# A change to a kernel

A Trainium2 kernel in Tile. Each change is traced through the code before it is run; then its result is given, and at the end why.

## The inputs

From the reference program:

~~~python
D_MODEL = 1024
BATCH = 1
SEQ = 256
DEPTH = 2
HGRN_HEADS = 8
HGRN_EXPAND = 128
HGRN_VDIM = 128
HGRN_KEY_WIDTH = HGRN_HEADS * HGRN_EXPAND
HGRN_VAL_WIDTH = HGRN_HEADS * HGRN_VDIM
HGRN_SCALE = HGRN_EXPAND ** -0.5
CHUNK = 64
F_MIN = 1e-6
CONV_CH = D_MODEL
CONV_K = 3
D_FF = 2816
N_EXPERTS = 8
TOP_K = 2
EPS = 1e-6
N_DENSE = (DEPTH + 1) // 2
N_MOE = DEPTH // 2
IN_SPLITS = (HGRN_KEY_WIDTH, HGRN_KEY_WIDTH, HGRN_VAL_WIDTH, HGRN_VAL_WIDTH,
             CONV_CH, CONV_CH, CONV_CH, D_MODEL, D_MODEL)
IN_WIDTH = sum(IN_SPLITS)
DEPTH_2 = 4
N_MIXERS = 3
N_HYENA = (DEPTH_2 + 2) // 3
N_ATTN = (DEPTH_2 + 1) // 3
N_POOL = DEPTH_2 // 3
HY_ORDER = 2
HY_SHORT = 3
HY_EMB = 33
HY_BANDS = (HY_EMB - 1) // 2
HY_FW = 64
HY_INNER = 2
HY_TARGET = 1e-2
HY_FAST_PCT = 0.3
HY_SLOW_PCT = 1.5
HY_MIN_DECAY = math.log(HY_TARGET) / HY_SLOW_PCT
HY_MAX_DECAY = math.log(HY_TARGET) / HY_FAST_PCT
HEAD_DIM = 64
N_HEADS = D_MODEL // HEAD_DIM
N_KV = N_HEADS // 4
WINDOW = 128
def setup_inputs(seed=0):
    out = dict(first_inputs(seed))
    for name, value in second_inputs(seed + 1).items():
        if name != "x":
            out[name + "_2"] = value
    return out
def setup_inputs(seed=0):
    import zlib
    import numpy as np
    out = dict(_drawn_inputs(seed))
    spreads = {}
    factors = {'lower_bounds': 3.55,
     'norm_mix_2': 2.992,
     'hy_b_in_2': 4.079,
     'hy_conv_b_2': 3.91,
     'hy_f_b1_2': 3.917,
     'hy_f_freq_2': 8.0,
     'at_q_gain_2': 8.0,
     'at_k_gain_2': 8.0,
     'at_sink_2': 8.0,
     'pl_b_2': 3.997,
     'pl_scale_2': 38.231,
     'norm_ffn_2': 4.029,
     'hy_b_out_2': 4.496,
     'rel_table_2': 3.459}
    for name, (base, spread) in spreads.items():
        noise = np.random.default_rng([zlib.crc32(name.encode()), seed]).standard_normal(out[name].shape)
        drawn = base * np.exp(spread * noise) if base else spread * noise
        out[name] = jnp.asarray(drawn.astype(out[name].dtype))
    for name, factor in factors.items():
        out[name] = (out[name] * factor).astype(out[name].dtype)
    return out
~~~

## The kernel

This version passes the check below. Parts that the changes do not touch are left out, as marked.

~~~python
# ... lines 1 to 5 stand in the diff
from concourse import mybir
from concourse.masks import make_identity
from concourse._compat import with_exitstack
F32 = mybir.dt.float32
F32R = mybir.dt.float32r
I32 = mybir.dt.int32
AF = mybir.ActivationFunctionType
ALU = mybir.AluOpType
AX = mybir.AxisListType
P = 128
L = 256
NT = 2
D = 1024
KB = D // P
FF = 2816
FK = FF // P
NE = 8
EPS = 1e-6
F_MIN = 1e-6
HEADS = 8
CHUNK = 64
HGRN_SCALE = 128 ** -0.5
NH = 16
NKV = 4
HD = 64
HALF = 512
NF = 2 * L
FW = 64
EMB = 33
STRIPS = [(c, min(HALF, FF - c)) for c in range(0, FF, HALF)]
VEC_ROWS = [
    ("norm_mix", 16), ("norm_ffn", 16), ("final_norm", 8), ("conv_w", 48),
    ("lower_bounds", 16), ("hgrn_norm_w", 2), ("norm_mix_2", 32), ("norm_ffn_2", 32),
# ... lines 39 to 48 left out
def shape_constants():
# ... lines 50 to 75 left out
    oh = np.zeros((32, 512), f32)
    oh[bucket[ok], np.nonzero(ok)[0]] = 1.0
    c["relhot"] = oh
    c["relmask"] = np.broadcast_to(np.where(ok, 0.0, -1e30).astype(f32), (NH, 512)).copy()
    s = np.arange(P)[:, None]
    tt = np.arange(P)[None, :]
    ms = [(s // 8 == tt // 8) & (s <= tt)]
    for h in (8, 16, 32, 64):
        ms.append((s // (2 * h) == tt // (2 * h)) & (s % (2 * h) < h) & (tt % (2 * h) >= h))
    c["lmask"] = np.stack(ms, 1).astype(np.uint8)
    pm = np.zeros((L, 4, L), np.float64)
    for g, wdw in enumerate((2, 4, 8, 16)):
        r = wdw // 2
        for q in range(L):
            a0, a1 = max(q - r, 0), min(q + r + 1, L)
            pm[a0:a1, g, q] += 1.0 / (a1 - a0)
            pm[q, g, q] -= 1.0
    c["poolm"] = pm.astype(f32)
# ... lines 94 to 98 left out
class Net:
    def __init__(self, ctx, tc, A):
        self.tc, self.nc, self.A = tc, tc.nc, A
        nc = self.nc
        self.cp = ctx.enter_context(tc.tile_pool(name="cp", bufs=1))
        self.wp = ctx.enter_context(tc.tile_pool(name="wp", bufs=1))
        self.ap = ctx.enter_context(tc.tile_pool(name="ap", bufs=1))
        self.sp = ctx.enter_context(tc.tile_pool(name="sp", bufs=1))
# ... lines 107 to 112 stand in the diff
    def big(self, shape, dt=F32):
        return self.ap.tile(shape, dt, tag="A", name=self.nm("A"), bufs=NBIG)
    def key(self, shape, dt=F32):
# ... lines 116 to 135 stand in the diff
    def setup(self):
        nc, cp, A = self.nc, self.cp, self.A
        self.ident = cp.tile([P, P], F32, name="ident")
        make_identity(nc, self.ident)
        self.xs = []
        for h in range(2):
            t = cp.tile([P, NT, HALF], F32, name=f"x{h}")
            nc.sync.dma_start(t, A["x"][0].rearrange("(n p) d -> p n d", p=P)[:, :, h * HALF:(h + 1) * HALF])
            self.xs.append(t)
        raw = self.tmp([P, VEC_N // P, P])
        nc.sync.dma_start(raw, A["vecs"].rearrange("(n p) d -> p n d", p=P))
        self.vecs = cp.tile([P, VEC_N], F32, name="vecs")
        pt = self.tbank()
# ... lines 149 to 151 left out
        self.mhalf = cp.tile([P, 32], F32, name="mhalf")
        nc.gpsimd.memset(self.mhalf, -0.5)
        self.lmask = cp.tile([P, 5, P], mybir.dt.uint8, name="lmask")
        nc.sync.dma_start(self.lmask, A["c_lmask"])
        self.scanm = cp.tile([P, L], F32, name="scanm")
        nc.sync.dma_start(self.scanm, A["c_scanm"])
    def rsqrt(self, out, ss, n, scale):
        nc = self.nc
        v = self.small(n)
        nc.gpsimd.tensor_scalar(v, ss, float(scale), EPS, op0=ALU.mult, op1=ALU.add)
        nc.gpsimd.tensor_tensor(out, v, self.mhalf[:, :n], op=ALU.pow)
    def weights(self, w, kb0, nkb, c0, ncol):
        nc = self.nc
        raw = self.ring([P, 4, HALF])
# ... lines 166 to 168 left out
        for k in range(0, nkb, 2):
            n = min(2, nkb - k)
            hi = self.wp.tile([P, 2, HALF], F32R, tag="wh", name=self.nm("wh"), bufs=NHI)
# ... lines 172 to 177 left out
    def split(self, ps, hi, lo, scale=None):
# ... lines 179 to 185 left out
    def mm3(self, out, ah, al, wh, wl, first, last):
        mm = self.nc.tensor.matmul
        mm(out, ah, wh, start=first, stop=False)
        mm(out, ah, wl, start=False, stop=False)
        mm(out, al, wh, start=False, stop=last)
    def transposed(self, src, hi, lo, kb0, scales=None):
        nc = self.nc
        n = src.shape[2] // P
        for j in range(0, n, 2):
            w = min(2, n - j)
            pt = self.tbank()
            for i in range(w):
                for tt in range(NT):
                    nc.tensor.transpose(pt[:, i * L + tt * P:i * L + (tt + 1) * P],
                                        src[:, tt, (j + i) * P:(j + i + 1) * P], self.ident)
            if scales is None:
                self.split(pt[:, :w * L].rearrange("p (k t) -> p k t", t=L),
                           hi[:, kb0 + j:kb0 + j + w, :], lo[:, kb0 + j:kb0 + j + w, :])
            else:
                for i in range(w):
                    self.split(pt[:, i * L:(i + 1) * L], hi[:, kb0 + j + i, :], lo[:, kb0 + j + i, :],
                               scales(kb0 + j + i))
    def operand(self, n=KB):
        hi = self.big([P, n, L], F32R)
        lo = self.big([P, n, L], F32R)
        return hi, lo
# ... lines 212 to 217 left out
    def rms(self, xs):
        nc = self.nc
        ss = self.small(4)
# ... lines 221 to 229 left out
    def strip(self, act, w, c0, n=HALF, nk=KB, kb_base=0):
        hi, lo = act
        pts = [self.bank() for _ in range(NT)]
        for k0 in range(0, nk, 4):
            nkb = min(4, nk - k0)
            parts = self.weights(w, k0, nkb, c0, n)
            for g in range(0, nkb, 2):
                for tt in range(NT):
                    for k in range(g, min(g + 2, nkb)):
                        kb = k0 + k
                        a, b = self.sl(hi, kb, tt), self.sl(lo, kb, tt)
                        self.mm3(pts[tt][:, :n], a, b, *parts[k], kb == 0, kb == nk - 1)
        return pts
# ... lines 243 to 247 left out
    def ffn(self, gain, w1, w3, w2):
# ... lines 249 to 262 left out
        def down(g, i):
            for h in range(2):
                po = self.strip(g, w2[8 * P * i:], h * HALF, HALF, min(8, FK - 8 * i))
# ... lines 266 to 299 left out
    def hybrid(self, layer):
        nc = self.nc
        A = self.A
# ... lines 303 to 307 left out
        C = self.key([P, HEADS, L])
        K = self.key([P, HEADS, L])
        Q = self.key([P, HEADS, L])
        V = self.key([P, NT, D])
# ... lines 312 to 320 left out
        for s in range(2):
            ps = self.strip(act, w, D + s * HALF)
            z = self.tmp([P, NT, HALF])
            for tt in range(NT):
                nc.scalar.activation(z[:, tt, :], ps[tt], AF.Copy, scale=r[:, tt:tt + 1])
            for j in (0, 2):
                pt = tpair(z, j)
                h = 4 * s + j
                nc.scalar.activation(C[:, h:h + 2, :], v2(pt), AF.Sigmoid)
                nc.scalar.activation(K[:, h:h + 2, :], v2(pt), AF.Sigmoid, scale=-1.0)
            if layer > 0:
                for h in range(4 * s, 4 * s + 4):
                    nc.vector.tensor_scalar(C[:, h, :], C[:, h, :], self.lb1[:, h:h + 1], self.lb[:, h:h + 1],
                                            op0=ALU.mult, op1=ALU.add)
                    nc.vector.tensor_scalar(K[:, h, :], K[:, h, :], self.lb1[:, h:h + 1], None, op0=ALU.mult)
            hs = C[:, 4 * s:4 * s + 4, :]
            nc.vector.tensor_scalar(hs, hs, F_MIN, None, op0=ALU.max)
        for s in range(2):
            hs = C[:, 4 * s:4 * s + 4, :]
            nc.scalar.activation(hs, hs, AF.Ln)
            for h in range(4 * s, 4 * s + 4):
                nc.vector.tensor_tensor_scan(C[:, h, :], self.scanm, C[:, h, :], 0.0, op0=ALU.mult, op1=ALU.add)
        for s in range(2):
            ps = self.strip(act, w, s * HALF)
            q = self.tmp([P, NT, HALF])
            for tt in range(NT):
                nc.scalar.activation(q[:, tt, :], ps[tt], AF.Sigmoid, scale=r[:, tt:tt + 1])
                nc.vector.scalar_tensor_tensor(q[:, tt, :], ps[tt], rq[:, tt:tt + 1], q[:, tt, :],
                                               op0=ALU.mult, op1=ALU.mult)
            for j in (0, 2):
                pt = tpair(q, j)
                nc.scalar.activation(Q[:, 4 * s + j:4 * s + j + 2, :], v2(pt), AF.Copy)
        for s in range(2):
# ... lines 354 to 396 stand in the diff
            b = self.tmp([P, NT, HALF])
            for tt in range(NT):
                nc.scalar.activation(b[:, tt, :], ps[tt], AF.Copy, scale=r[:, tt:tt + 1])
            ps = self.strip(act, w, 6 * D + s * HALF)
# ... lines 401 to 404 left out
            for j in (0, 2):
                pt = v2(tpair(b, j))
                for i in range(2):
                    kb = 4 * s + j + i
                    cw = lambda tap: self.vec("conv_w", layer * 24 + tap * 8 + kb)
                    a = acc[:, j + i, :]
                    nc.scalar.activation(a, pt[:, i, :], AF.Copy, scale=cw(2))
# ... lines 412 to 415 left out
            ps = self.strip(act, w, 5 * D + s * HALF)
            c = self.tmp([P, NT, HALF])
            for tt in range(NT):
                nc.scalar.activation(c[:, tt, :], ps[tt], AF.Copy, scale=r[:, tt:tt + 1])
            for j in (0, 2):
                pt = v2(tpair(c, j))
# ... lines 422 to 427 stand in the diff
            for s in range(2):
                ps = self.strip(act, w, c0 + s * HALF)
                for tt in range(NT):
                    nc.scalar.activation(t[:, tt, s * HALF:(s + 1) * HALF], ps[tt], AF.Sigmoid,
                                         scale=r[:, tt:tt + 1])
        mh, ml = self.operand()
        for h in range(2):
            hs = slice(h * HALF, (h + 1) * HALF)
            pa = self.strip((oh, ol), A["w_proj_hgrn"][layer], h * HALF)
            pb = self.strip((cvh, cvl), A["w_proj_conv"][layer], h * HALF)
            m = self.tmp([P, NT, HALF])
            for tt in range(NT):
                nc.vector.tensor_tensor(m[:, tt, :], pa[tt], ga[:, tt, hs], op=ALU.mult)
                nc.vector.tensor_tensor(gb[:, tt, hs], pb[tt], gb[:, tt, hs], op=ALU.mult)
                nc.vector.tensor_tensor(m[:, tt, :], m[:, tt, :], gb[:, tt, hs], op=ALU.add)
            self.transposed(m, mh, ml, 4 * h)
        for h in range(2):
            po = self.strip((mh, ml), A["w_out"][layer], h * HALF)
# ... lines 446 to 453 stand in the diff
            for tt in range(NT):
                ps = self.tbank()
                for i in range(4):
# ... lines 457 to 468 stand in the diff
        nc.vector.tensor_tensor(zk, zk, k, op=ALU.mult)
        gram(zk, zq, 0)
        for lvl, h in ((1, 8), (2, 16), (3, 32), (4, 64)):
# ... lines 472 to 475 left out
            ref = view(c, 0)[:, :, h - 1:h].to_broadcast([P, nb, h])
            nc.vector.tensor_tensor(view(z, 0), ref, view(c, 0), op=ALU.subtract)
            if h < 64:
                nc.vector.tensor_tensor(view(z, 1), view(c, 1), ref, op=ALU.subtract)
                nc.scalar.activation(z, z, AF.Exp)
            else:
                z2 = self.tmp([P, 4, L])
                ch = lambda t, j: t[:, :, j * CHUNK:(j + 1) * CHUNK]
                tot = lambda j: c[:, :, (j + 1) * CHUNK - 1:(j + 1) * CHUNK].to_broadcast([P, 4, CHUNK])
                nc.vector.tensor_tensor(ch(z2, 0), ch(z, 0), tot(1), op=ALU.add)
                nc.vector.tensor_tensor(ch(z2, 1), tot(1), ch(c, 1), op=ALU.subtract)
# ... lines 487 to 494 left out
            gram(z, z, lvl)
        nc.vector.tensor_tensor(z2[:, :, :P], z2[:, :, :P], k[:, :, :P], op=ALU.mult)
        nc.vector.tensor_tensor(z2[:, :, P:], z2[:, :, P:], q[:, :, P:], op=ALU.mult)
# ... lines 498 to 504 stand in the diff
        nc.sync.dma_start(rw, A["router_w"][0].rearrange("(k p) e -> p k e", p=P))
        rh, rl = self.tmp([P, KB, NE], F32R), self.tmp([P, KB, NE], F32R)
        nc.scalar.activation(rh, rw, AF.Copy)
        nc.vector.tensor_tensor(rl, rw, rh.bitcast(F32), op=ALU.subtract)
        hi, lo = act
        lg = self.small(16).rearrange("p (n e) -> p n e", e=NE)
        iota = self.cp.tile([P, P], F32, name="iota")
        ioti = self.cp.tile([P, P], I32, name="ioti")
        nc.gpsimd.iota(ioti, [[1, P]], base=0, channel_multiplier=0)
        nc.gpsimd.tensor_copy(iota, ioti)
        mask = self.cp.tile([P, NT, NE], F32, name="mask")
        gate = self.cp.tile([P, NT, NE], F32, name="gate")
        ps = self.tbank()
        for tt in range(NT):
            for kb in range(KB):
# ... lines 520 to 524 left out
                nc.tensor.matmul(o, b, rl[:, kb, :], start=False, stop=kb == KB - 1)
        for tt in range(NT):
            l = lg[:, tt, :]
            nc.vector.tensor_scalar(l, ps[:, tt * NE:(tt + 1) * NE], r[:, tt:tt + 1], None, op0=ALU.mult)
            top = self.small(8)
            nc.vector.max(top, l)
            idx = self.small(8, mybir.dt.uint32)
            nc.vector.max_index(idx, top, l)
            idf = self.small(8)
            nc.vector.tensor_copy(idf, idx)
            o0, o1 = self.small(8), self.small(8)
# ... lines 536 to 538 left out
            e = self.small(3)
            nc.vector.tensor_tensor(e[:, 0:1], top[:, 1:2], top[:, 0:1], op=ALU.subtract)
# ... lines 541 to 559 left out
        for tt in range(NT):
# ... lines 561 to 564 left out
    def moe(self):
        nc, A = self.nc, self.A
        r = self.rms(self.xs)
        gain = lambda kb: self.vec("norm_ffn", 8 + kb)
# ... lines 569 to 578 left out
        ps = self.tbank()
        for tt in range(NT):
# ... lines 581 to 628 left out
    def expert(self, e, xh, xl, new, pt, r, gate):
        nc, A = self.nc, self.A
        w1, w3, w2 = A["expert_w1"][0][e], A["expert_w3"][0][e], A["expert_w2"][0][e]
        def strip(ps, ah, al, w, c0, n, nk, first=True, last=True):
            for k0 in range(0, nk, 4):
                nkb = min(4, nk - k0)
                parts = self.weights(w, k0, nkb, c0, n)
                for k in range(nkb):
                    kb = k0 + k
                    self.mm3(ps[:, :n], ah[:, kb, :], al[:, kb, :], *parts[k], first and kb == 0, last and kb == nk - 1)
        def up(strips):
            g2 = self.big([P, 2, 8, P], F32R)
            for c0, n in strips:
# ... lines 642 to 646 left out
                tp = self.tbank()
# ... lines 648 to 650 left out
                self.split(tp[:, :n].rearrange("p (k t) -> p k t", t=P), g2[:, 0, kb:kb + m, :], g2[:, 1, kb:kb + m, :])
            return g2
        po = []
        def down(g2, i):
            if not po:
                po.extend(self.bank() for _ in range(2))
            for h in range(2):
                strip(po[h], g2[:, 0], g2[:, 1], w2[8 * P * i:], h * HALF, HALF, min(8, FK - 8 * i), i == 0, i == 2)
# ... lines 659 to 664 left out
        for h in range(2):
            yh, yl = self.tmp([P, HALF], F32R), self.tmp([P, HALF], F32R)
            self.split(po[h], yh, yl, gate)
            for tt in range(NT):
                ps = self.tbank()
# ... lines 670 to 682 left out
    def broadcast(self, row):
        n = row.shape[0]
        t = self.tmp([P, n])
        self.nc.sync.dma_start(t, row.unsqueeze(0).to_broadcast([P, n]))
# ... lines 687 to 700 stand in the diff
        nc.vector.tensor_scalar(n, n, -magic, None, op0=ALU.add)
        c1 = 6.28125
        c2 = float(np.float32(0.0019340515136718750))
        c3 = 2.0 * math.pi - c1 - c2
        for c in (c1, c2, c3):
            nc.vector.scalar_tensor_tensor(a, n, -c, a, op0=ALU.mult, op1=ALU.add)
        pi = 3.1415925
        nc.vector.tensor_scalar(a, a, -pi, pi, op0=ALU.max, op1=ALU.min)
# ... lines 709 to 723 stand in the diff
        tp = self.tbank()
# ... lines 725 to 739 stand in the diff
        inv = self.cp.tile([P, 16], F32, name=self.nm("inv"))
        for ch in range(2):
            cs = slice(ch * HALF, (ch + 1) * HALF)
            dec = self.ring([P, NT, HALF])
            nc.sync.dma_start(dec, A["c_decay"].rearrange("(n p) c -> p n c", p=P)[:, :, cs])
            for o in range(2):
                w3 = self.ring([FW, 2, HALF])
                nc.sync.dma_start(w3, A["hy_f_w3_2"][s].rearrange("k (d o c) -> k d o c", d=2, o=2)[:, :, o, cs])
                eo = []
                pn = self.tbank()
                for tt in range(NT):
                    f = self.tmp([P, 2, HALF])
                    for d in range(2):
                        ps = self.bank()
# ... lines 754 to 759 left out
                    nc.vector.tensor_tensor(t[:, 1, :], f[:, 0, :], f[:, 1, :], op=ALU.subtract)
                    eo.append(t)
# ... lines 762 to 766 left out
                sums = self.small(16)
                nc.vector.tensor_copy(sums, pn[:, :16])
                nc.vector.tensor_reduce(inv[:, o * 8 + ch * 4:o * 8 + ch * 4 + 4],
                                        sums.rearrange("p (t i d) -> p i t d", t=2, d=2), axis=AX.XY, op=ALU.add)
                for ri in range(2):
                    for fb in range(2):
                        ps = self.bank()
                        for tt in range(NT):
                            f0 = ri * L + fb * P
                            nc.tensor.matmul(ps, dft[:, tt, f0:f0 + P], eo[tt][:, ri, :], start=tt == 0,
                                             stop=tt == NT - 1)
                        nc.scalar.activation(K[o][ri][:, fb, cs], ps, AF.Copy)
        nc.vector.reciprocal(inv, inv)
        return K, inv
    def hyena(self, i, s, filt):
        nc, A = self.nc, self.A
# ... lines 783 to 789 stand in the diff
            for tt in range(NT):
                x = self.xs[h][:, tt, :]
                nc.gpsimd.tensor_tensor(x, x, bo[:, h * HALF:(h + 1) * HALF], op=ALU.add)
        def project(c0):
            out = self.big([P, KB, L])
            for st in range(2):
                ps = self.strip(act, w, c0 + st * HALF)
                p = self.tmp([P, NT, HALF])
                for tt in range(NT):
                    nc.scalar.activation(p[:, tt, :], ps[tt], AF.Copy, scale=r[:, tt:tt + 1])
                for j in range(0, 4, 2):
                    pt = self.tbank()
# ... lines 802 to 806 left out
                    for q in range(2):
                        kb = 4 * st + j + q
                        cb = c0 // P + kb
                        tap = lambda n: self.vec("hy_conv_w_2", s * 72 + n * 24 + cb)
                        nc.scalar.activation(pb[:, q, :], pt[:, q * L:(q + 1) * L], AF.Identity,
                                             bias=self.vec("hy_b_in_2", s * 24 + cb))
                        y = out[:, kb, :]
                        nc.vector.tensor_scalar(y, pb[:, q, :], tap(1), self.vec("hy_conv_b_2", s * 24 + cb),
# ... lines 815 to 817 left out
                        nc.vector.scalar_tensor_tensor(y[:, :L - 1], pb[:, q, 1:], tap(2), y[:, :L - 1],
                                                       op0=ALU.mult, op1=ALU.add)
            return out
# ... lines 821 to 828 stand in the diff
            for h in range(2):
                for j in range(0, 4, 2):
                    kb = 4 * h + j
                    zz = z[:, kb:kb + 2, :]
                    nc.vector.tensor_tensor(zz, zz, gate[:, kb:kb + 2, :], op=ALU.mult)
                    if o == 1:
                        self.split(zz, zh[:, kb:kb + 2, :], zl[:, kb:kb + 2, :])
        for h in range(2):
            po = self.strip((zh, zl), A["hy_w_out_2"][s], h * HALF)
            for tt in range(NT):
                x = self.xs[h][:, tt, :]
                nc.vector.tensor_tensor(x, x, po[tt], op=ALU.add)
    def long_conv(self, o, h, s, z, K, inv):
        nc = self.nc
        zt = self.tmp([P, NT, HALF])
        for tt in range(NT):
            pt = self.tbank()
            for q in range(4):
# ... lines 847 to 853 stand in the diff
                ps = self.bank()
                f0 = ri * L + fb * P
                for tt in range(NT):
# ... lines 857 to 876 stand in the diff
                nc.vector.scalar_tensor_tensor(zz, ps[:, q * L:(q + 1) * L],
                                               inv[:, o * 8 + kb + q:o * 8 + kb + q + 1], zz,
                                               op0=ALU.mult, op1=ALU.add)
    def rel_bias(self):
        nc, A = self.nc, self.A
# ... lines 882 to 887 left out
        ps = self.tbank()
        nc.tensor.matmul(ps[:NH, :], tab, hot, start=True, stop=True)
        row = self.tmp([NH, 512])
        nc.vector.tensor_tensor(row, ps[:NH, :], msk, op=ALU.add)
        line = self.dp.tile([NH, 512], F32, name="relline")
# ... lines 893 to 899 stand in the diff
    def attention(self, i, line):
        nc, A = self.nc, self.A
        r = self.rms(self.xs)
        act = self.normed(lambda kb: self.vec("norm_mix_2", i * 8 + kb))
        w = A["at_w_qkv_2"][0]
        anti = self.cp.tile([P, P], F32, name="anti")
        nc.sync.dma_start(anti, A["c_anti"])
        sink = self.small(NH)
        nc.sync.dma_start(sink, A["at_sink_2"][0].unsqueeze(0).to_broadcast([P, NH]))
        def head_norm(dst, ps, tt, nh, mul):
            sq = self.tmp([P, nh, HD])
            p3 = ps.rearrange("p (h d) -> p h d", d=HD)
            nc.scalar.activation(sq, p3, AF.Square, scale=r[:, tt:tt + 1])
            ss, rn = self.small(nh), self.small(nh)
            nc.vector.tensor_reduce(ss, sq, axis=AX.X, op=ALU.add)
            self.rsqrt(rn, ss, nh, 1.0 / HD)
            if mul != 1.0:
                nc.gpsimd.tensor_scalar(rn, rn, mul, None, op0=ALU.mult)
            nc.vector.scalar_tensor_tensor(dst, p3, r[:, tt:tt + 1], rn.unsqueeze(2).to_broadcast([P, nh, HD]),
# ... lines 919 to 930 stand in the diff
                for tt in range(NT):
                    nc.tensor.transpose(pt[:, q * L + tt * P:q * L + (tt + 1) * P],
# ... lines 933 to 945 stand in the diff
                    for tt in range(NT):
                        nc.tensor.matmul(pt[:, q * L + tt * P:q * L + (tt + 1) * P],
# ... lines 948 to 954 stand in the diff
                for tt in range(NT):
                    lt = self.tmp([P, 4, L])
                    pq = [self.bank() for _ in range(2)]
                    for pr in range(2):
                        for q in range(2):
                            pb = slice(q * HD, (q + 1) * HD)
                            nc.tensor.matmul(pq[q][:, pr * L:(pr + 1) * L], qT[pb, 2 * gg + pr, tt * P:(tt + 1) * P],
                                             kT[pb, kv, :], start=True, stop=True)
# ... lines 963 to 966 left out
                    m, nm, es, den = (self.small(4) for _ in range(4))
                    sk = sink[:, 4 * kv:4 * kv + 4]
                    nc.vector.tensor_reduce(m, lt, axis=AX.X, op=ALU.max)
                    nc.vector.tensor_tensor(m, m, sk, op=ALU.max)
                    nc.vector.tensor_scalar(nm, m, -1.0, None, op0=ALU.mult)
                    nc.vector.tensor_tensor(es, sk, m, op=ALU.subtract)
                    nc.scalar.activation(es, es, AF.Exp)
                    for q in range(4):
                        nc.scalar.activation(lt[:, q, :], lt[:, q, :], AF.Exp, bias=nm[:, q:q + 1],
# ... lines 976 to 978 left out
                    po = self.tbank()
                    for pr in range(2):
                        pt = self.bank()
# ... lines 982 to 986 left out
                        nc.scalar.activation(pT, pt.rearrange("p (k t) -> p k t", t=P), AF.Copy)
                        for q in range(2):
                            hh = 2 * pr + q
                            for sb in range(2):
                                nc.tensor.matmul(po[:, hh * HD:(hh + 1) * HD], pT[:, 2 * q + sb, :],
                                                 V[:, sb, kv * HD:(kv + 1) * HD], start=sb == 0, stop=sb == 1)
# ... lines 993 to 998 stand in the diff
                    for tt in range(NT):
                        nc.tensor.matmul(pt[:, q * L + tt * P:q * L + (tt + 1) * P],
                                         o[:, tt, (j + q) * P:(j + q + 1) * P], anti, start=True, stop=True)
                kb = 4 * st + j
                self.split(pt.rearrange("p (k t) -> p k t", t=L), oh[:, kb:kb + 2, :], ol[:, kb:kb + 2, :])
        for h in range(2):
            po = self.strip((oh, ol), A["at_w_o_2"][0], h * HALF)
            for tt in range(NT):
                x = self.xs[h][:, tt, :]
                nc.vector.tensor_tensor(x, x, po[tt], op=ALU.add)
    def pool(self, i):
        nc, A = self.nc, self.A
        r = self.rms(self.xs)
        pm = self.ring([P, NT, 4, L])
        nc.sync.dma_start(pm, A["c_poolm"].rearrange("(n p) g t -> p n g t", p=P))
# ... lines 1014 to 1016 left out
        dh, dl = self.operand()
        for h in range(2):
            xn = self.tmp([P, NT, HALF])
            for tt in range(NT):
                nc.scalar.activation(xn[:, tt, :], self.xs[h][:, tt, :], AF.Copy, scale=r[:, tt:tt + 1])
            for j in (0, 2):
                ps = self.bank()
                for q in range(2):
                    kb = 4 * h + j + q
                    for tt in range(NT):
                        nc.tensor.matmul(ps[:, q * L:(q + 1) * L], xn[:, tt, (j + q) * P:(j + q + 1) * P],
                                         pm[:, tt, kb // 2, :], start=tt == 0, stop=tt == NT - 1)
                for q in range(2):
                    kb = 4 * h + j + q
                    self.split(ps[:, q * L:(q + 1) * L], dh[:, kb, :], dl[:, kb, :],
                               self.vec("norm_mix_2", i * 8 + kb))
# ... lines 1033 to 1036 left out
        for h in range(2):
            parts = self.weights(w, 4 * h, 4, 0, L)
            for tt in range(NT):
                ps = self.bank()
# ... lines 1041 to 1049 left out
    def run(self, out, stages):
        nc, A = self.nc, self.A
        self.setup()
        self.lower_bound()
        gain = lambda name, i: (lambda kb: self.vec(name, i * 8 + kb))
        for st in stages:
            if st == "hybrid0":
                self.hybrid(0)
            elif st == "ffn0":
                self.ffn(gain("norm_ffn", 0), A["dense_w1"][0], A["dense_w3"][0], A["dense_w2"][0])
            elif st == "hybrid1":
# ... lines 1061 to 1067 stand in the diff
            elif st == "hyena0":
                self.hyena(0, 0, self.f0 if "moe" in stages else self.filters(0))
            elif st == "hyena1":
                self.hyena(3, 1, self.f1 if "attn" in stages else self.filters(1))
# ... lines 1072 to 1078 stand in the diff
            elif st.startswith("ffn2_"):
                i = int(st[5:])
# ... lines 1081 to 1092 stand in the diff
          "expert_w1", "expert_w3", "expert_w2", "final_norm", "hy_w_in_2", "hy_f_w1_2", "hy_f_b1_2", "hy_f_wi_2",
          "hy_f_bi_2", "hy_f_w3_2", "hy_f_freq_2", "hy_w_out_2", "hy_b_out_2", "at_w_qkv_2", "at_sink_2",
          "at_w_o_2", "rel_table_2", "pl_w_2", "pl_b_2", "pl_scale_2", "ff_w_gate_2", "ff_w_up_2", "ff_w_down_2"]
@with_exitstack
def tile_kernel(ctx: ExitStack, tc: tile.TileContext, A, out, stages=STAGES):
    Net(ctx, tc, A).run(out, stages)
def arrays_of(inputs):
    arrays = {n: np.ascontiguousarray(inputs[n]) for n in DIRECT}
    rows = []
    for n, c in VEC_ROWS:
        a = np.asarray(inputs[n]).reshape(-1)
        if a.size == HD:
            a = np.concatenate([a, a])
        rows.append(a.reshape(c, P))
    rows.append(np.zeros((VEC_N - VEC_USED, P), np.float32))
# ... lines 1108 to 1111 left out
def kernel(**inputs):
    import concourse.bacc as bacc
    from concourse.bass_utils import run_bass_kernel_spmd
    nc = bacc.Bacc("TRN2", target_bir_lowering=False, num_devices=1)
    arrays = arrays_of(inputs)
    A = {n: nc.dram_tensor(f"in_{n}_dram", a.shape, mybir.dt.from_np(a.dtype), kind="ExternalInput").ap()
         for n, a in arrays.items()}
    out = nc.dram_tensor("out_0_dram", (1, L, D), F32, kind="ExternalOutput").ap()
# ... lines 1120 to 1123 left out
~~~

## The check

Each version is built for the chip and then run in the instruction-level simulator with its race detector on. The run must end, and the outputs must be finite and agree with the reference within bounds. A version can fail by a data race, a semaphore race, a deadlock, NaN or inf, wrong values, a read of memory that it has not written, or a refusal by the build. The simulator fills memory that was never written with NaN and refuses most reads of bytes that still belong to an earlier tile. Tile gives a tile its slot at its first write; tiles of one tag take their slots in the order in which the code first writes them, while other ready work may be reordered; a deadlock over slots is found when the kernel is built.

## Change 1, to the kernel above

~~~diff
--- before.py
+++ after.py
@@ -1,5 +1,5 @@
 import math
-from contextlib import ExitStack
+from contextlib import ExitStack, contextmanager
 import numpy as np
 import concourse.bass as bass
 import concourse.tile as tile
@@ -107,6 +107,8 @@
         self.dp = ctx.enter_context(tc.tile_pool(name="dp", bufs=1, space=bass.MemoryType.DRAM))
         self.pm = ctx.enter_context(tc.tile_pool(name="pm", bufs=1, space=bass.MemoryType.PSUM))
         self.uid = 0
+        self.side = False
+        self.dft = None
     def nm(self, s):
         self.uid += 1
         return f"{s}_{self.uid}"
@@ -116,20 +118,26 @@
         return self.ap.tile(shape, dt, tag="K", name=self.nm("K"), bufs=4)
     def ring(self, shape, dt=F32):
         return self.wp.tile(shape, dt, tag="wr", name=self.nm("wr"), bufs=NRAW)
-    def after(self, ins, gate):
-        self.tc.add_manual_dep(ins.ins if hasattr(ins, "ins") else ins, gate,
-                               mybir.DependencyInfo(mybir.DependencyClass.NoSync, mybir.DependencyReason.DATA),
-                               reason="order")
+    @contextmanager
+    def on_side(self):
+        was, self.side = self.side, True
+        yield
+        self.side = was
     def tmp(self, shape, dt=F32):
         if math.prod(shape[1:]) <= HALF:
-            return self.sp.tile(shape, dt, tag="U", name=self.nm("U"), bufs=NTMP2)
-        return self.sp.tile(shape, dt, tag="T", name=self.nm("T"), bufs=NTMP)
+            tag, bufs = ("SU", NSIDE2) if self.side else ("U", NTMP2)
+        else:
+            tag, bufs = ("S", NSIDE) if self.side else ("T", NTMP)
+        return self.sp.tile(shape, dt, tag=tag, name=self.nm(tag), bufs=bufs)
     def small(self, n, dt=F32):
         return self.sp.tile([P, n], dt, tag="s", name=self.nm("s"), bufs=24)
     def bank(self):
-        return self.pm.tile([P, HALF], F32, tag="mm", name=self.nm("mm"), bufs=6)
+        if self.side:
+            return self.tbank()
+        return self.pm.tile([P, HALF], F32, tag="mm", name=self.nm("mm"), bufs=4)
     def tbank(self):
-        return self.pm.tile([P, HALF], F32, tag="tp", name=self.nm("tp"), bufs=2)
+        tag = "fl" if self.side else "tp"
+        return self.pm.tile([P, HALF], F32, tag=tag, name=self.nm(tag), bufs=2)
     def vec(self, name, i=0, n=1):
         o = VEC_OFF[name] + i
         return self.vecs[:, o:o + n]
@@ -354,43 +362,10 @@
             ps = self.strip(act, w, 2 * D + s * HALF)
             for tt in range(NT):
                 nc.scalar.activation(V[:, tt, s * HALF:(s + 1) * HALF], ps[tt], AF.Copy, scale=r[:, tt:tt + 1])
-        S01 = self.big([P, NT, HEADS, P])
-        nc.gpsimd.memset(S01, 0.0)
-        self.S = [S01[:, 0], S01[:, 1], self.big([P, HEADS, P])]
-        for g in range(2):
-            self.scores(C, K, Q, g)
-        G = self.big([P, NT, D])
-        for s in range(2):
-            ps = self.strip(act, w, 3 * D + s * HALF)
-            for tt in range(NT):
-                gs = G[:, tt, s * HALF:(s + 1) * HALF]
-                nc.scalar.activation(gs, ps[tt], AF.Sigmoid, scale=r[:, tt:tt + 1])
-                nc.vector.scalar_tensor_tensor(gs, ps[tt], r[:, tt:tt + 1], gs, op0=ALU.mult, op1=ALU.mult)
-        oh, ol = self.operand()
-        for g in range(2):
-            o = self.tmp([P, NT, HALF])
-            for tt in range(NT):
-                po = self.bank()
-                for i in range(4):
-                    h = 4 * g + i
-                    ob = po[:, i * P:(i + 1) * P]
-                    vs = lambda n: V[:, n, h * P:(h + 1) * P]
-                    if tt == 0:
-                        nc.tensor.matmul(ob, self.S[0][:, h, :], vs(0), start=True, stop=True)
-                    else:
-                        nc.tensor.matmul(ob, self.S[1][:, h, :], vs(1), start=True, stop=False)
-                        nc.tensor.matmul(ob, self.S[2][:, h, :], vs(0), start=False, stop=True)
-                sq = self.tmp([P, 4, P])
-                po3 = po.rearrange("p (h v) -> p h v", v=P)
-                nc.scalar.activation(sq, po3, AF.Square)
-                ss, ro = self.small(4), self.small(4)
-                nc.vector.tensor_reduce(ss, sq, axis=AX.X, op=ALU.add)
-                self.rsqrt(ro, ss, 4, 1.0 / P)
-                ot = o[:, tt, :].rearrange("p (h v) -> p h v", v=P)
-                nc.vector.tensor_tensor(ot, po3, ro.unsqueeze(2).to_broadcast([P, 4, P]), op=ALU.mult)
-                gs = G[:, tt, g * HALF:(g + 1) * HALF]
-                nc.vector.tensor_tensor(o[:, tt, :], o[:, tt, :], gs, op=ALU.mult)
-            self.transposed(o, oh, ol, 4 * g, lambda kb: self.vec("hgrn_norm_w", layer))
+        S = []
+        with self.on_side():
+            for g in range(2):
+                S.append(self.scores(C, K, Q, g))
         cvh, cvl = self.operand()
         for s in range(2):
             ps = self.strip(act, w, 4 * D + s * HALF)
@@ -422,6 +397,16 @@
                 nc.vector.tensor_tensor(acc[:, j:j + 2, :], acc[:, j:j + 2, :], pt, op=ALU.mult)
                 kb = 4 * s + j
                 self.split(acc[:, j:j + 2, :], cvh[:, kb:kb + 2, :], cvl[:, kb:kb + 2, :])
+        G = self.key([P, NT, D])
+        for s in range(2):
+            ps = self.strip(act, w, 3 * D + s * HALF)
+            for tt in range(NT):
+                gs = G[:, tt, s * HALF:(s + 1) * HALF]
+                nc.scalar.activation(gs, ps[tt], AF.Sigmoid, scale=r[:, tt:tt + 1])
+                nc.vector.scalar_tensor_tensor(gs, ps[tt], r[:, tt:tt + 1], gs, op0=ALU.mult, op1=ALU.mult)
+        oh, ol = self.operand()
+        with self.on_side():
+            self.recurrence_out(S, V, G, oh, ol, self.vec("hgrn_norm_w", layer))
         ga = self.key([P, NT, D])
         gb = self.key([P, NT, D])
         for t, c0 in ((ga, 7 * D), (gb, 8 * D)):
@@ -446,8 +431,37 @@
             for tt in range(NT):
                 x = self.xs[h][:, tt, :]
                 nc.vector.tensor_tensor(x, x, po[tt], op=ALU.add)
+    def recurrence_out(self, S, V, G, oh, ol, gain):
+        nc = self.nc
+        for g in range(2):
+            o = self.tmp([P, NT, HALF])
+            for tt in range(NT):
+                po = self.bank()
+                for i in range(4):
+                    h = 4 * g + i
+                    ob = po[:, i * P:(i + 1) * P]
+                    vs = lambda n: V[:, n, h * P:(h + 1) * P]
+                    if tt == 0:
+                        nc.tensor.matmul(ob, S[g][0][:, i, :], vs(0), start=True, stop=True)
+                    else:
+                        nc.tensor.matmul(ob, S[g][1][:, i, :], vs(1), start=True, stop=False)
+                        nc.tensor.matmul(ob, S[g][2][:, i, :], vs(0), start=False, stop=True)
+                sq = self.tmp([P, 4, P])
+                po3 = po.rearrange("p (h v) -> p h v", v=P)
+                nc.scalar.activation(sq, po3, AF.Square)
+                ss, ro = self.small(4), self.small(4)
+                nc.vector.tensor_reduce(ss, sq, axis=AX.X, op=ALU.add)
+                self.rsqrt(ro, ss, 4, 1.0 / P)
+                ot = o[:, tt, :].rearrange("p (h v) -> p h v", v=P)
+                nc.vector.tensor_tensor(ot, po3, ro.unsqueeze(2).to_broadcast([P, 4, P]), op=ALU.mult)
+                gs = G[:, tt, g * HALF:(g + 1) * HALF]
+                nc.vector.tensor_tensor(o[:, tt, :], o[:, tt, :], gs, op=ALU.mult)
+            self.transposed(o, oh, ol, 4 * g, lambda kb: gain)
     def scores(self, C, K, Q, g):
         nc = self.nc
+        s01 = self.tmp([P, NT, 4, P])
+        nc.gpsimd.memset(s01, 0.0)
+        S = [s01[:, 0], s01[:, 1], self.tmp([P, 4, P])]
         hs = slice(4 * g, 4 * g + 4)
         c, k, q = C[:, hs, :], K[:, hs, :], Q[:, hs, :]
         def gram(lhs, rhs, lvl):
@@ -457,12 +471,12 @@
                     tb = slice(tt * P, (tt + 1) * P)
                     nc.tensor.matmul(ps[:, i * P:(i + 1) * P], lhs[:, i, tb], rhs[:, i, tb], start=True, stop=True)
                 m = self.lmask[:, lvl, :].unsqueeze(1).to_broadcast([P, 4, P])
-                nc.vector.copy_predicated(self.S[tt][:, hs, :], m, ps.rearrange("p (h t) -> p h t", t=P))
+                nc.vector.copy_predicated(S[tt], m, ps.rearrange("p (h t) -> p h t", t=P))
         d = self.tmp([P, 4, L])
         c8 = c.rearrange("p h (b j) -> p (h b) j", j=8)
         mid = c8[:, :, 3:4].to_broadcast([P, 4 * L // 8, 8])
         nc.vector.tensor_tensor(d.rearrange("p h (b j) -> p (h b) j", j=8), c8, mid, op=ALU.subtract)
-        zq, zk = self.tmp([P, 4, L]), self.tmp([P, 4, L])
+        zq, zk = self.tmp([P, 4, L]), d
         nc.scalar.activation(zq, d, AF.Exp)
         nc.scalar.activation(zk, d, AF.Exp, scale=-1.0)
         nc.vector.tensor_tensor(zq, zq, q, op=ALU.mult)
@@ -498,7 +512,8 @@
         ps = self.tbank()
         for i in range(4):
             nc.tensor.matmul(ps[:, i * P:(i + 1) * P], z2[:, i, :P], z2[:, i, P:], start=True, stop=True)
-        nc.scalar.activation(self.S[2][:, hs, :], ps.rearrange("p (h t) -> p h t", t=P), AF.Copy)
+        nc.scalar.activation(S[2], ps.rearrange("p (h t) -> p h t", t=P), AF.Copy)
+        return S
     def route(self, r, act):
         nc, A, cp = self.nc, self.A, self.sp
         rw = self.tmp([P, KB, NE])
@@ -687,14 +702,13 @@
         return t
     def dft_consts(self):
         nc, cp, A = self.nc, self.cp, self.A
-        t = self.ring([P, 2, 4 * L])
+        t = self.cp.tile([P, 2, 4 * L], F32, name="dft")
         self.dft = t[:, 0].rearrange("p (n f) -> p n f", n=NT)
         self.idft = t[:, 1].rearrange("p (n f) -> p n f", n=4)
         nc.sync.dma_start(self.dft, A["c_dft"].rearrange("(n p) f -> p n f", p=P))
         nc.sync.dma_start(self.idft, A["c_idft"].rearrange("(n p) f -> p n f", p=P))
-    def sine(self, h, ps, b, fr):
-        nc = self.nc
-        a, n = self.tmp([FW, L]), self.tmp([FW, L])
+    def sine(self, h, ps, b, fr, a, n):
+        nc = self.nc
         nc.vector.tensor_scalar(a, ps, b, fr, op0=ALU.add, op1=ALU.mult)
         magic = 1.5 * 2.0 ** 23
         nc.vector.tensor_scalar(n, a, 1.0 / (2.0 * math.pi), magic, op0=ALU.mult, op1=ALU.add)
@@ -709,15 +723,14 @@
         nc.scalar.activation(h, a, AF.Sin)
     def filters(self, s):
         nc, A = self.nc, self.A
-        dft = self.ring([P, NT, NF])
-        nc.sync.dma_start(dft, A["c_dft"].rearrange("(n p) f -> p n f", p=P))
-        zt = self.tmp([EMB, L])
+        if self.dft is None:
+            self.dft_consts()
+        dft = self.dft
+        fin = self.tmp([FW, HALF])
+        zt, w1, wi, row = fin[:EMB, :L], fin[:EMB, L:L + FW], fin[:, L + FW:L + 3 * FW], fin[:4, L + 3 * FW:]
         nc.sync.dma_start(zt, A["c_zt"])
-        w1 = self.tmp([EMB, FW])
         nc.sync.dma_start(w1, A["hy_f_w1_2"][s])
-        wi = self.tmp([FW, 2, FW])
-        nc.sync.dma_start(wi, A["hy_f_wi_2"][s].rearrange("j a b -> a j b"))
-        row = self.tmp([4, FW])
+        nc.sync.dma_start(wi.rearrange("a (j b) -> a j b", j=2), A["hy_f_wi_2"][s].rearrange("j a b -> a j b"))
         nc.sync.dma_start(row[0:1, :], A["hy_f_b1_2"][s:s + 1, :])
         nc.sync.dma_start(row[1:3, :], A["hy_f_bi_2"][s])
         nc.sync.dma_start(row[3:4, :], A["hy_f_freq_2"][s:s + 1, :])
@@ -725,15 +738,14 @@
         nc.tensor.transpose(tp[:FW, :4], row, self.ident[:4, :4])
         cols = self.small(4)
         nc.vector.tensor_copy(cols[:FW], tp[:FW, :4])
+        work = self.tmp([FW, 4, L])
         h = self.tmp([FW, L])
-        ps = self.tbank()
-        nc.tensor.matmul(ps[:FW, :L], w1, zt, start=True, stop=True)
-        self.sine(h, ps[:FW, :L], cols[:FW, 0:1], cols[:FW, 3:4])
-        for j in range(2):
+        for j in range(3):
             ps = self.tbank()
-            nc.tensor.matmul(ps[:FW, :L], wi[:, j, :], h, start=True, stop=True)
-            h = self.tmp([FW, L])
-            self.sine(h, ps[:FW, :L], cols[:FW, 1 + j:2 + j], cols[:FW, 3:4])
+            lhs, rhs = (w1, zt) if j == 0 else (wi[:, (j - 1) * FW:j * FW], work[:, j - 1, :])
+            nc.tensor.matmul(ps[:FW, :L], lhs, rhs, start=True, stop=True)
+            self.sine(h if j == 2 else work[:, j, :], ps[:FW, :L], cols[:FW, j:j + 1], cols[:FW, 3:4],
+                      work[:, 2, :], work[:, 3, :])
         ones = self.small(1)
         nc.gpsimd.memset(ones, 1.0)
         K = [[self.key([P, NT, D]) for _ in range(2)] for _ in range(2)]
@@ -783,7 +795,6 @@
         r = self.rms(self.xs)
         act = self.normed(lambda kb: self.vec("norm_mix_2", i * 8 + kb))
         K, inv = filt
-        self.dft_consts()
         w = A["hy_w_in_2"][s]
         bo = self.broadcast(A["hy_b_out_2"][s])
         for h in range(2):
@@ -821,8 +832,9 @@
         z = project(2 * D)
         zh = zl = None
         for o in range(2):
-            for h in range(2):
-                self.long_conv(o, h, s, z, K, inv)
+            with self.on_side():
+                for h in range(2):
+                    self.long_conv(o, h, s, z, K, inv)
             gate = project(o * D)
             if o == 1:
                 zh, zl = self.operand()
@@ -847,7 +859,7 @@
                 nc.tensor.transpose(pt[:, q * P:(q + 1) * P], z[:, 4 * h + q, tt * P:(tt + 1) * P], self.ident)
             nc.scalar.activation(zt[:, tt, :], pt, AF.Copy)
         cs = slice(h * HALF, (h + 1) * HALF)
-        Y = self.big([P, 4, HALF])
+        Ys = []
         for fb in range(2):
             pz = []
             for ri in range(2):
@@ -857,20 +869,21 @@
                     nc.tensor.matmul(ps, self.dft[:, tt, f0:f0 + P], zt[:, tt, :], start=tt == 0, stop=tt == NT - 1)
                 pz.append(ps)
             kr, ki = K[o][0][:, fb, cs], K[o][1][:, fb, cs]
-            t = self.tmp([P, 2, HALF])
-            nc.vector.tensor_tensor(Y[:, fb, :], pz[0], kr, op=ALU.mult)
-            nc.vector.tensor_tensor(t[:, 0, :], pz[1], ki, op=ALU.mult)
-            nc.vector.tensor_tensor(Y[:, 2 + fb, :], pz[0], ki, op=ALU.mult)
-            nc.vector.tensor_tensor(t[:, 1, :], pz[1], kr, op=ALU.mult)
-            nc.vector.tensor_tensor(Y[:, fb, :], Y[:, fb, :], t[:, 0, :], op=ALU.subtract)
-            nc.vector.tensor_tensor(Y[:, 2 + fb, :], Y[:, 2 + fb, :], t[:, 1, :], op=ALU.add)
+            Y, t0, t1 = self.tmp([P, 2, HALF]), self.tmp([P, HALF]), self.tmp([P, HALF])
+            Ys.append(Y)
+            nc.vector.tensor_tensor(Y[:, 0, :], pz[0], kr, op=ALU.mult)
+            nc.vector.tensor_tensor(t0, pz[1], ki, op=ALU.mult)
+            nc.vector.tensor_tensor(Y[:, 1, :], pz[0], ki, op=ALU.mult)
+            nc.vector.tensor_tensor(t1, pz[1], kr, op=ALU.mult)
+            nc.vector.tensor_tensor(Y[:, 0, :], Y[:, 0, :], t0, op=ALU.subtract)
+            nc.vector.tensor_tensor(Y[:, 1, :], Y[:, 1, :], t1, op=ALU.add)
         for j in range(0, 4, 2):
             ps = self.bank()
             kb = 4 * h + j
             for q in range(2):
                 for fb in range(4):
-                    nc.tensor.matmul(ps[:, q * L:(q + 1) * L], Y[:, fb, (j + q) * P:(j + q + 1) * P],
-                                     self.idft[:, fb, :], start=fb == 0, stop=fb == 3)
+                    nc.tensor.matmul(ps[:, q * L:(q + 1) * L],
+                                     Ys[fb % 2][:, fb // 2, (j + q) * P:(j + q + 1) * P], self.idft[:, fb, :], start=fb == 0, stop=fb == 3)
             for q in range(2):
                 zz = z[:, kb + q, :]
                 nc.vector.tensor_scalar(zz, zz, self.vec("hy_f_bias_2", s * 16 + o * 8 + kb + q), None, op0=ALU.mult)
@@ -893,7 +906,7 @@
         nc.sync.dma_start(line, row)
         return line
     def bias_of(self, line, g):
-        t = self.ring([P, 4, 384])
+        t = self.big([P, 4, 384])
         base = line[4 * g:4 * g + 4, :]
         self.nc.sync.dma_start(t, bass.AP(tensor=base.tensor, offset=base.offset, ap=[[1, P], [512, 4], [1, 384]]))
         return t
@@ -919,12 +932,13 @@
                                            op0=ALU.mult, op1=ALU.mult)
         ps = self.strip(act, w, NH * HD)
         kn = self.tmp([P, NT, NKV, 2, HD])
-        V = self.big([P, NT, NKV * HD])
+        kv_tile = self.big([P, 6, L])
+        kT = kv_tile[:, :4, :]
+        V = kv_tile[:, 4:, :]
         for tt in range(NT):
             head_norm(kn[:, tt, :, 0, :], ps[tt][:, :L], tt, NKV, 1.0)
             nc.vector.tensor_copy(kn[:, tt, :, 1, :], kn[:, tt, :, 0, :])
             nc.scalar.activation(V[:, tt, :], ps[tt][:, L:], AF.Copy, scale=r[:, tt:tt + 1])
-        kT = self.big([P, NKV, L])
         for j in (0, 2):
             pt = self.tbank()
             for q in range(2):
@@ -933,13 +947,13 @@
                                         kn[:, tt, j + q, :, :].rearrange("p a d -> p (a d)"), self.ident)
             nc.scalar.activation(kT[:, j:j + 2, :], pt.rearrange("p (k t) -> p k t", t=L), AF.Copy,
                                  scale=self.vec("at_k_gain_2"))
-        oh, ol = self.operand()
+        qTs = self.big([P, KB, L])
         for st in range(2):
             ps = self.strip(act, w, st * HALF)
             qn = self.tmp([P, NT, HALF])
             for tt in range(NT):
                 head_norm(qn[:, tt, :].rearrange("p (h d) -> p h d", d=HD), ps[tt], tt, 8, HD ** -0.5)
-            qT = self.big([P, 4, L])
+            qT = qTs[:, 4 * st:4 * st + 4, :]
             for j in (0, 2):
                 pt = self.tbank()
                 for q in range(2):
@@ -948,7 +962,10 @@
                                          qn[:, tt, (j + q) * P:(j + q + 1) * P], anti, start=True, stop=True)
                 nc.scalar.activation(qT[:, j:j + 2, :], pt.rearrange("p (k t) -> p k t", t=L), AF.Copy,
                                      scale=self.vec("at_q_gain_2"))
-            o = self.big([P, NT, HALF])
+        os = self.big([P, NT, D])
+        for st in range(2):
+            qT = qTs[:, 4 * st:4 * st + 4, :]
+            o = os[:, :, st * HALF:(st + 1) * HALF]
             for gg in range(2):
                 kv = 2 * st + gg
                 bias = self.bias_of(line, kv)
@@ -993,6 +1010,8 @@
                     nc.vector.tensor_tensor(o[:, tt, gg * L:(gg + 1) * L].rearrange("p (h d) -> p h d", d=HD),
                                             po[:, :L].rearrange("p (h d) -> p h d", d=HD),
                                             den.unsqueeze(2).to_broadcast([P, 4, HD]), op=ALU.mult)
+            if st == 0:
+                oh, ol = self.operand()
             for j in (0, 2):
                 pt = self.tbank()
                 for q in range(2):
@@ -1061,7 +1080,8 @@
                 self.hybrid(1)
             elif st == "moe":
                 if "hyena0" in stages:
-                    self.f0 = self.filters(0)
+                    with self.on_side():
+                        self.f0 = self.filters(0)
                 self.moe()
             elif st == "final":
                 self.final_norm()
@@ -1072,7 +1092,8 @@
             elif st == "attn":
                 line = self.rel_bias()
                 if "hyena1" in stages:
-                    self.f1 = self.filters(1)
+                    with self.on_side():
+                        self.f1 = self.filters(1)
                 self.attention(1, line)
             elif st == "pool":
                 self.pool(2)
@@ -1081,12 +1102,14 @@
                 self.ffn(gain("norm_ffn_2", i), A["ff_w_gate_2"][i], A["ff_w_up_2"][i], A["ff_w_down_2"][i])
         for h in range(2):
             nc.sync.dma_start(out[0].rearrange("(n p) d -> p n d", p=P)[:, :, h * HALF:(h + 1) * HALF], self.xs[h])
-NBIG = 7
-NTMP = 5
+NRAW = 4
+NHI = 4
+NLO = 3
+NBIG = 6
+NTMP = 3
 NTMP2 = 5
-NRAW = 5
-NHI = 4
-NLO = 4
+NSIDE = 4
+NSIDE2 = 2
 STAGES = ["hybrid0", "ffn0", "hybrid1", "moe", "final", "hyena0", "ffn2_0", "attn", "ffn2_1", "pool", "ffn2_2",
           "hyena1", "ffn2_3"]
 DIRECT = ["x", "w_in", "w_proj_hgrn", "w_proj_conv", "w_out", "dense_w1", "dense_w3", "dense_w2", "router_w",
~~~

### Trace

1. The diff, hunk by hunk.
- Imports and `__init__`: `contextmanager`, `self.side`, `self.dft = None`.
- `after` is removed and `on_side` is added. Under it `tmp` uses tags "S" (4 slots) and "SU" (2 slots), and `bank` and `tbank` use PSUM tag "fl" (2). "mm" drops from 6 to 4.
- `hybrid`: `scores` runs on the side and returns `S`. `G` moves to tag "K", after the conv branch. The output loop becomes `recurrence_out`, on the side.
- `scores`: `s01` and `S[2]` come from `tmp`, and `zk` aliases `d`.
- `dft_consts`: a permanent `cp` tile, loaded once from `filters`.
- `sine` and `filters`: scratch is passed in, inputs are packed in `fin`, and `work` is new.
- `hyena` and `long_conv`: run on the side, with `Y` split into two `tmp` tiles.
- `bias_of` and `attention`: the bias moves to "A", `kv_tile`, `qTs` and `os` are new, and `oh, ol` come later.
- `run`: `filters` runs on the side.
- Constants: NRAW 4, NLO 3, NBIG 6, NTMP 3, NSIDE 4, NSIDE2 2.

2. PSUM count. "mm" 4 + "tp" 2 + "fl" 2 is 8 banks, against the 8 per partition that the Trainium skill, "PSUM — Partial Sum Buffer", gives. The merge loop holds `pa` and `pb` together, two banks each, which is exactly 4.

3. SBUF. "A" loses 8 KiB. "T" loses two 4 KiB slots. "S" adds 4 × 4 KiB, "SU" adds 2 × 2 KiB, and `dft` adds 2 × 1024 × 4 = 8 KiB. One `wr` slot goes (8 KiB for `[P, 4, HALF]`), and so does one lo slot, whose tile line is left out. The additions total 28 KiB, and the removals total 24 KiB plus the lo slot. Net growth is 4 KiB at most, and the full total cannot be formed.

4. Calls of `self.after`: none is printed. The left-out lines are untouched, so a call there cannot be judged.

5. Tag choice in `scores`. `s01` has 2·4·128 = 1024 elements, above `HALF`, so it goes to "S". `S[2]` has 512 elements, so it goes to "SU". `d`, `zq` and `z2` have 1024 and go to "S". The line creating `z` is left out. The two `S[2]` tiles fill both "SU" slots.

6. "S" occupancy, g = 0: `s01` (live until `recurrence_out`), `d`, `zq`, then the level tiles. For g = 1: `s01`(0) and `s01`(1) are pinned, and `d` and `zq` take the other two slots. Both free after `gram(zk, zq, 0)`. If `z` is made once per level, the levels rotate through two slots, and at level 4 `z` and `z2` need exactly two. Count 4 of 4 fits, as far as the printed lines show.

7. The alias `zk = d`. `activation(zq, d, AF.Exp)` reads `d` before `activation(zk, d, AF.Exp, scale=-1.0)` overwrites the same elements in place. No later printed line reads `d`, so the values are unchanged.

8. Indices in `recurrence_out`. `S[g][tt][:, i, :]` is written by `copy_predicated(S[tt], ...)` over the zeroed `s01`, with head `4g + i` at local index `i`. `vs` uses the global `h`. The operands agree with the old code.

9. "K" (4 slots) holds `C`, `K`, `Q`, `V`. `G` is the fifth tile and takes a slot once `scores` has finished with `C`. `ga` and `gb` take those of `K` and `Q`. No reader of those three depends on `G`, so no cycle forms here.

10. "SU" in `recurrence_out`. Can `sq` get a slot? `sq = self.tmp([P, 4, P])` has 512 elements and is made inside `on_side`, so its tag is "SU" with `bufs=NSIDE2`, which is 2. Order of first writes on "SU" in `hybrid(0)`:
- `S[0][2]`, by `activation(S[2], ...)` at the end of `scores(g=0)`.
- `S[1][2]`, the same line for g = 1.
- `sq` for (g=0, tt=0), then (0,1), (1,0), (1,1).

Both slots are taken when the first `sq` is written. `S[0][2]` has its last read in `matmul(ob, S[g][2][:, i, :], vs(0), start=False, stop=True)` at g = 0, tt = 1. That matmul group needs its inputs and a second "fl" bank, not `sq`.

11. Following the banks. `po`(0,0) takes one "fl" bank, since `bank` falls to `tbank` on the side. It stays live until `sq` and `ot` read it. `po`(0,1) takes the second bank, free once `scores` ended. Its matmuls follow those of tt = 0 on TensorE and read `S[0][1]`, `S[0][2]` and `V`, all written. Ready work may be reordered, so they run, `S[0][2]` is released, and `sq`(0,0) gets that slot. `sq`(0,1) reuses it after `tensor_reduce`. The suspicion of step 10 does not reach a cycle.

12. Rest of `recurrence_out`. `o` for g = 0 is the third "S" tile. `transposed` takes "fl" banks after the `po` tiles are read into `o`. In code order they come before `po`(1,0), and nothing they need waits on g = 1. For g = 1, `sq` has the freed slot. "A" holds `act` (2), `cvh/cvl`, `oh/ol`: 6 of 6. `mh, ml` need `act` released, which follows the `ga`/`gb` strips, written earlier in the code.

13. `filters` on the side. `fin` is 64 × 512: `zt` columns 0–255, `w1` 256–319, `wi` 320–447, `row` 448–511. Each read stays inside the partitions its DMA wrote. `fin` and `h` fill "SU", and `fin` frees after the j = 2 matmul. `work[:, 0]` and `work[:, 1]` are the outputs for j = 0 and 1, and rows 2 and 3 are scratch. The bias column `j` matches the old 0, 1, 2.

14. "fl" in the filter loop. `pn` holds one bank from its first write on, while each later `ps` for d = 0, 1 cycles through the other. This works if each `ps` is emptied into `f[:, d]` alone; those lines are left out. "S" holds `f`, `t`, `f`, `t` at most: 4.

15. `long_conv`. "S" holds `zt`, `Y`(0), `Y`(1): 3. "SU" holds `t0`, `t1`. `pz` takes both "fl" banks, freed after four multiplies. Old `Y[:, fb]` was re0, re1, im0, im1. New `Ys[fb % 2][:, fb // 2]` gives fb = 1 → `Ys[1][:, 0]` (re1) and fb = 2 → `Ys[0][:, 1]` (im0), the same order. `self.dft` is loaded at "moe", before "hyena0". "A" in `hyena`: `act`, `z`, `gate`, `zh`, `zl` make 6, the first gate being dead by then.

16. `attention`, tag "A": `act` 2, `kv_tile`, `qTs` make 4. The printed uses of `act` end with the q strips. The bias (1536 elements, under 2048) and `os` join, and at st = 0 `oh, ol` follow: `kv_tile`, `qTs`, `os`, `oh`, `ol`, bias make 6 of 6. The second bias of st = 1 waits only on the first one's readers. `V` is `[P, 2, 256]` as before.

17. "T" at 3. Conv branch: `b`, `acc`, `c`, plus anything made in left-out lines 401–404. `pool` and `moe` temporaries are partly left out. No printed place holds more than three.

18. Weighing. No certain fault was found. Several tags run exactly full. The riskiest new access is `sq` on "SU", closed by the tt = 1 matmul that reads `S[g][2]` into the second "fl" bank. The remaining risk is a slot deadlock in the left-out lines of `filters`, `scores` or the "T" users. The forecast is a pass.

Verdict before the run: it passes the check (chance of passing: 57 in 100).

### Result

The version passed the check.

## Why change 1 passed

A near version deadlocked:

~~~text
DeadlockException: Deadlock detected!
Tile SU_1098_6179 (needed by I-6180, InstDMACopy from kernel.py::735) is waiting for a slot of tag 'SU' of pool 'sp' (bufs=2); all of that tag's slots are held by SU_1096_6175, SU_1097_6177.
Tile wr_1152_6361 (needed by I-6362, InstDMACopy from kernel.py::763) is waiting for a slot of tag 'wr' of pool 'wp' (bufs=4); all of that tag's slots are held by wr_1120_6235, wr_1121_6237, wr_1136_6298, wr_1151_6359.
If the tiles on a line above must be live at the same time, raise bufs= for their tag or give some of them another tag.
  line 1147, in kernel: with tile.TileContext(nc) as tc:
~~~

From that version to this one:

~~~diff
--- before.py
+++ after.py
@@ -708,7 +708,6 @@
         nc.sync.dma_start(self.dft, A["c_dft"].rearrange("(n p) f -> p n f", p=P))
         nc.sync.dma_start(self.idft, A["c_idft"].rearrange("(n p) f -> p n f", p=P))
-    def sine(self, h, ps, b, fr):
-        nc = self.nc
-        a, n = self.tmp([FW, L]), self.tmp([FW, L])
+    def sine(self, h, ps, b, fr, a, n):
+        nc = self.nc
         nc.vector.tensor_scalar(a, ps, b, fr, op0=ALU.add, op1=ALU.mult)
         magic = 1.5 * 2.0 ** 23
@@ -728,11 +727,9 @@
             self.dft_consts()
         dft = self.dft
-        zt = self.tmp([EMB, L])
+        fin = self.tmp([FW, HALF])
+        zt, w1, wi, row = fin[:EMB, :L], fin[:EMB, L:L + FW], fin[:, L + FW:L + 3 * FW], fin[:4, L + 3 * FW:]
         nc.sync.dma_start(zt, A["c_zt"])
-        w1 = self.tmp([EMB, FW])
         nc.sync.dma_start(w1, A["hy_f_w1_2"][s])
-        wi = self.tmp([FW, 2, FW])
-        nc.sync.dma_start(wi, A["hy_f_wi_2"][s].rearrange("j a b -> a j b"))
-        row = self.tmp([4, FW])
+        nc.sync.dma_start(wi.rearrange("a (j b) -> a j b", j=2), A["hy_f_wi_2"][s].rearrange("j a b -> a j b"))
         nc.sync.dma_start(row[0:1, :], A["hy_f_b1_2"][s:s + 1, :])
         nc.sync.dma_start(row[1:3, :], A["hy_f_bi_2"][s])
@@ -742,13 +739,12 @@
         cols = self.small(4)
         nc.vector.tensor_copy(cols[:FW], tp[:FW, :4])
+        work = self.tmp([FW, 4, L])
         h = self.tmp([FW, L])
-        ps = self.tbank()
-        nc.tensor.matmul(ps[:FW, :L], w1, zt, start=True, stop=True)
-        self.sine(h, ps[:FW, :L], cols[:FW, 0:1], cols[:FW, 3:4])
-        for j in range(2):
+        for j in range(3):
             ps = self.tbank()
-            nc.tensor.matmul(ps[:FW, :L], wi[:, j, :], h, start=True, stop=True)
-            h = self.tmp([FW, L])
-            self.sine(h, ps[:FW, :L], cols[:FW, 1 + j:2 + j], cols[:FW, 3:4])
+            lhs, rhs = (w1, zt) if j == 0 else (wi[:, (j - 1) * FW:j * FW], work[:, j - 1, :])
+            nc.tensor.matmul(ps[:FW, :L], lhs, rhs, start=True, stop=True)
+            self.sine(h if j == 2 else work[:, j, :], ps[:FW, :L], cols[:FW, j:j + 1], cols[:FW, 3:4],
+                      work[:, 2, :], work[:, 3, :])
         ones = self.small(1)
         nc.gpsimd.memset(ones, 1.0)
~~~

The tightest place is tag "SU". Inside `on_side`, `tmp` gives every tile of at most `HALF` elements per partition this tag, with `NSIDE2 = 2` slots. The deciding rule comes from the check and the message: a tile gets its slot at its first write, one tag's tiles are first written in code order, and more simultaneously live tiles than `bufs` is a deadlock at build.

In the near version `zt` and `w1` take both slots. They are released by `matmul(ps[:FW, :L], w1, zt, ...)` alone, but the message reports `SU_1098_6179`, needed by the DMA `I-6180`, waiting while `SU_1096_6175` and `SU_1097_6177` hold the slots; counted from the hunk header, line 735 of that version is the DMA into `wi`, so these are `wi`, `zt` and `w1`. The message does not print the whole cycle, but the code gives it: that matmul's `ps` is first written after `tp` on tag "fl", `tp` is first written by the transpose of `row`, and `row` is first written after `wi` on "SU". The message's "wr" line points at line 763, the DMA into `w3` later in `filters`; the readers of those tiles are left out. The count fails in any case: `wi` stays live until the last matmul, and the first `sine` needs `a` and `n` together, which makes three tiles on two slots. The original kernel was protected by tag "U" with `NTMP2 = 5`.

This version packs the four inputs into `fin = self.tmp([FW, HALF])` (256 + 64 + 128 + 64 = 512 columns). It moves the scratch into `work`, whose 1024 elements select tag "S". Of the printed tiles of `filters`, only `fin` and `h` then need "SU". The near version produced no program, so nothing reached a chip; this version on a chip is not run.

The trace in hindsight. Step 13 decided it: "`fin` and `h` fill "SU"". Steps 10 and 11 closed another full use of that tag.

Step 18 ranked `sq` as the riskiest access; the failure shown for the near version lies on the same tag in `filters`.

Step 13 overcounts in the word "fill": `h` is first written by the `Sin` activation of j = 2, after the last matmul that reads `fin`, so the two need not hold slots together. Step 1 is wrong to list `hyena` as running on the side: only its calls of `long_conv` are inside `on_side`. The count of step 14 is an upper bound, and the left-out lines decide whether it is reached.

Steps 3, 4, 6, 14 and 17 rested on left-out lines or an unformed total. The pass settles them for build and simulator: SBUF fits, no call of `self.after` is reached, and "S", "fl" and "T" do not deadlock.

To carry over. When a routine is moved onto a pool tag with fewer slots, list every tile it creates under the new tag, helper scratch included, and count how many are live at once against `bufs`.
